# Decay factors of the SSD mixer: cumulative log-decays staged through a DRAM tile and broadcast back, replacing the masked factor matmuls

A Trainium2 kernel in Tile, reviewed for correctness before it was run.

## The reference

~~~python
import math
import jax
import jax.numpy as jnp
from jax import lax
import numpy as np
D_MODEL = 1024
BATCH = 1
SEQ = 1024
DEPTH = 2
D_INNER = 2 * D_MODEL
N_BRANCH = 4
BRANCH_W = D_INNER // N_BRANCH
HGRN_HEADS = 4
RET_HEADS = 4
RET_DECAY_EXP0 = 5.0
ROPE_BASE = 10000.0
SSM_HEAD_DIM = 64
SSM_HEADS = BRANCH_W // SSM_HEAD_DIM
SSM_GROUPS = 2
SSM_STATE = 128
SSM_CONV = 4
SSM_CONV_CH = BRANCH_W + 2 * SSM_GROUPS * SSM_STATE
SSM_DT_MIN = 0.001
SSM_DT_MAX = 0.1
GLA_HEADS = 4
GLA_KEY_W = BRANCH_W // 2
GLA_LOWRANK = 16
GLA_GATE_TEMP = 16.0
CHUNK = 64
EPS = 1e-6
IN_SPLITS = (
    BRANCH_W, BRANCH_W, BRANCH_W, BRANCH_W,
    BRANCH_W, BRANCH_W, BRANCH_W, BRANCH_W,
    BRANCH_W, SSM_CONV_CH, SSM_HEADS,
    GLA_KEY_W, GLA_KEY_W, BRANCH_W, BRANCH_W, GLA_LOWRANK,
)
IN_PROJ_W = 8 * BRANCH_W + BRANCH_W + SSM_CONV_CH + SSM_HEADS + 2 * GLA_KEY_W + 2 * BRANCH_W + GLA_LOWRANK
kernel_name = 'hybrid_parallel_heads_decoder'
def rmsnorm(x, g):
    xf = x.astype(jnp.float32)
    y = xf * lax.rsqrt(jnp.mean(xf * xf, axis=-1, keepdims=True) + EPS)
    return (y * g.astype(jnp.float32)).astype(x.dtype)
def group_rmsnorm(y, g, n_groups):
    b, l, w = y.shape
    yf = y.astype(jnp.float32).reshape(b, l, n_groups, w // n_groups)
    yf = yf * lax.rsqrt(jnp.mean(yf * yf, axis=-1, keepdims=True) + EPS)
    return (yf.reshape(b, l, w) * g.astype(jnp.float32)).astype(y.dtype)
def to_heads(t, n_heads):
    b, l, w = t.shape
    return t.reshape(b, l, n_heads, w // n_heads).transpose(0, 2, 1, 3)
def from_heads(t):
    b, h, l, d = t.shape
    return t.transpose(0, 2, 1, 3).reshape(b, l, h * d)
def to_chunks(t):
    b, h, l = t.shape[:3]
    return jnp.moveaxis(t.reshape(b, h, l // CHUNK, CHUNK, *t.shape[3:]), 2, 0)
def from_chunks(t):
    n, b, h, c, d = t.shape
    return jnp.moveaxis(t, 0, 2).reshape(b, h, n * c, d)
def chunked_scalar_decay(q, k, v, log_a):
    out_dtype = v.dtype
    q, k, v, log_a = (t.astype(jnp.float32) for t in (q, k, v, log_a))
    b, h, _, dk = q.shape
    dv = v.shape[-1]
    causal = jnp.tril(jnp.ones((CHUNK, CHUNK), dtype=bool))
    def step(state, inp):
        qc, kc, vc, ac = inp
        cum = jnp.cumsum(ac, axis=-1)
        rel = jnp.where(causal, cum[..., :, None] - cum[..., None, :], -jnp.inf)
        scores = jnp.einsum('bhtd,bhsd->bhts', qc, kc) * jnp.exp(rel)
        o = (jnp.einsum('bhts,bhsv->bhtv', scores, vc)
             + jnp.einsum('bhtd,bhdv->bhtv', qc * jnp.exp(cum)[..., None], state))
        k_to_end = kc * jnp.exp(cum[..., -1:] - cum)[..., None]
        state = (state * jnp.exp(cum[..., -1])[..., None, None]
                 + jnp.einsum('bhsd,bhsv->bhdv', k_to_end, vc))
        return state, o
    state0 = jnp.zeros((b, h, dk, dv), jnp.float32)
    _, o = lax.scan(step, state0, (to_chunks(q), to_chunks(k), to_chunks(v), to_chunks(log_a)))
    return from_chunks(o).astype(out_dtype)
def chunked_vector_decay(q, k, v, log_f):
    out_dtype = v.dtype
    q, k, v, log_f = (t.astype(jnp.float32) for t in (q, k, v, log_f))
    b, h, _, dk = q.shape
    dv = v.shape[-1]
    causal = jnp.tril(jnp.ones((CHUNK, CHUNK), dtype=bool))[..., None]
    def step(state, inp):
        qc, kc, vc, fc = inp
        cum = jnp.cumsum(fc, axis=-2)
        rel = jnp.where(causal, cum[..., :, None, :] - cum[..., None, :, :], -jnp.inf)
        scores = jnp.einsum('bhtd,bhsd,bhtsd->bhts', qc, kc, jnp.exp(rel))
        o = (jnp.einsum('bhts,bhsv->bhtv', scores, vc)
             + jnp.einsum('bhtd,bhdv->bhtv', qc * jnp.exp(cum), state))
        k_to_end = kc * jnp.exp(cum[..., -1:, :] - cum)
        state = (state * jnp.exp(cum[..., -1, :])[..., None]
                 + jnp.einsum('bhsd,bhsv->bhdv', k_to_end, vc))
        return state, o
    state0 = jnp.zeros((b, h, dk, dv), jnp.float32)
    _, o = lax.scan(step, state0, (to_chunks(q), to_chunks(k), to_chunks(v), to_chunks(log_f)))
    return from_chunks(o).astype(out_dtype)
def causal_depthwise_conv(u, w, bias):
    y = lax.conv_general_dilated(
        u, w[:, None, :].astype(u.dtype), window_strides=(1,),
        padding=[(SSM_CONV - 1, 0)], dimension_numbers=('NWC', 'WIO', 'NWC'),
        feature_group_count=u.shape[-1])
    return y + bias.astype(u.dtype)
def rotary(t):
    d = t.shape[-1]
    l = t.shape[2]
    inv_freq = ROPE_BASE ** (-jnp.arange(0, d, 2, dtype=jnp.float32) / d)
    ang = jnp.arange(l, dtype=jnp.float32)[:, None] * inv_freq[None, :]
    cos, sin = jnp.cos(ang), jnp.sin(ang)
    tf = t.astype(jnp.float32)
    t1, t2 = tf[..., : d // 2], tf[..., d // 2:]
    return jnp.concatenate([t1 * cos - t2 * sin, t1 * sin + t2 * cos], axis=-1).astype(t.dtype)
def hgrn2_branch(q_in, f_in, i_in, g_in, lower_bound, onorm_g):
    q = to_heads(jax.nn.silu(q_in), HGRN_HEADS)
    lb = lower_bound.astype(jnp.float32)
    log_f = jnp.logaddexp(jnp.log(lb), jnp.log1p(-lb) + jax.nn.log_sigmoid(f_in.astype(jnp.float32)))
    k = -jnp.expm1(log_f)
    o = chunked_vector_decay(q, to_heads(k, HGRN_HEADS), to_heads(i_in, HGRN_HEADS),
                             to_heads(log_f, HGRN_HEADS))
    return group_rmsnorm(from_heads(o), onorm_g, HGRN_HEADS) * jax.nn.silu(g_in)
def retention_branch(q_in, k_in, v_in, g_in, onorm_g):
    dk = BRANCH_W // RET_HEADS
    q = rotary(to_heads(q_in, RET_HEADS))
    k = rotary(to_heads(k_in, RET_HEADS)) * (dk ** -0.5)
    b, _, l, _ = q.shape
    log_gamma = jnp.log1p(-jnp.exp2(-(RET_DECAY_EXP0 + jnp.arange(RET_HEADS, dtype=jnp.float32))))
    log_a = jnp.broadcast_to(log_gamma[None, :, None], (b, RET_HEADS, l))
    o = chunked_scalar_decay(q, k, to_heads(v_in, RET_HEADS), log_a)
    return group_rmsnorm(from_heads(o), onorm_g, RET_HEADS) * jax.nn.silu(g_in)
def ssd_branch(z_in, xbc_in, dt_in, conv_w, conv_b, dt_bias, a_log, d_skip, norm_g):
    xbc = jax.nn.silu(causal_depthwise_conv(xbc_in, conv_w, conv_b))
    xs, bmat, cmat = jnp.split(xbc, [BRANCH_W, BRANCH_W + SSM_GROUPS * SSM_STATE], axis=-1)
    b, l, _ = xs.shape
    heads_per_group = SSM_HEADS // SSM_GROUPS
    def group_to_heads(m):
        m = m.reshape(b, l, SSM_GROUPS, SSM_STATE).transpose(0, 2, 1, 3)
        return jnp.repeat(m, heads_per_group, axis=1)
    dt = jax.nn.softplus(dt_in.astype(jnp.float32) + dt_bias.astype(jnp.float32)).transpose(0, 2, 1)
    a = -jnp.exp(a_log.astype(jnp.float32))
    xh = to_heads(xs, SSM_HEADS).astype(jnp.float32)
    y = chunked_scalar_decay(group_to_heads(cmat), group_to_heads(bmat),
                             xh * dt[..., None], dt * a[None, :, None])
    y = y + d_skip.astype(jnp.float32)[None, :, None, None] * xh
    y = from_heads(y).astype(z_in.dtype) * jax.nn.silu(z_in)
    return group_rmsnorm(y, norm_g, SSM_GROUPS)
def gla_branch(q_in, k_in, v_in, g_in, lr_in, w_gk2, b_gk2, onorm_g):
    dk = GLA_KEY_W // GLA_HEADS
    gk = jnp.einsum('blr,rk->blk', lr_in, w_gk2) + b_gk2
    log_f = jax.nn.log_sigmoid(gk.astype(jnp.float32)) / GLA_GATE_TEMP
    q = to_heads(q_in, GLA_HEADS) * (dk ** -0.5)
    o = chunked_vector_decay(q, to_heads(k_in, GLA_HEADS), to_heads(v_in, GLA_HEADS),
                             to_heads(log_f, GLA_HEADS))
    return group_rmsnorm(from_heads(o), onorm_g, GLA_HEADS) * jax.nn.silu(g_in)
def setup_inputs(seed: int = 0) -> dict:
    key = jax.random.key(seed)
    ks = jax.random.split(key, 20)
    f32 = jnp.float32
    def nrm(k, shape, scale):
        return scale * jax.random.normal(k, shape, f32)
    def gain(k, shape):
        return 1.0 + 0.01 * jax.random.normal(k, shape, f32)
    dt = jnp.exp(jax.random.uniform(ks[11], (DEPTH, SSM_HEADS), f32,
                                    math.log(SSM_DT_MIN), math.log(SSM_DT_MAX)))
    return {
        'x': jax.random.normal(ks[0], (BATCH, SEQ, D_MODEL), f32),
        'c': jax.random.normal(ks[1], (BATCH, D_MODEL), f32),
        'w_ada': nrm(ks[2], (DEPTH, D_MODEL, 3 * D_MODEL), 0.5 * D_MODEL ** -0.5),
        'b_ada': nrm(ks[3], (DEPTH, 3 * D_MODEL), 0.01),
        'norm_g': gain(ks[4], (DEPTH, D_MODEL)),
        'w_in': nrm(ks[5], (DEPTH, D_MODEL, IN_PROJ_W), D_MODEL ** -0.5),
        'hgrn_lb_logits': nrm(ks[6], (DEPTH, BRANCH_W), 0.1),
        'hgrn_onorm_g': gain(ks[7], (DEPTH, BRANCH_W)),
        'ret_onorm_g': gain(ks[8], (DEPTH, BRANCH_W)),
        'ssm_conv_w': nrm(ks[9], (DEPTH, SSM_CONV, SSM_CONV_CH), SSM_CONV ** -0.5),
        'ssm_conv_b': nrm(ks[10], (DEPTH, SSM_CONV_CH), 0.01),
        'ssm_dt_bias': dt + jnp.log(-jnp.expm1(-dt)),
        'ssm_a_log': jnp.log(jax.random.uniform(ks[12], (DEPTH, SSM_HEADS), f32, 1.0, 16.0)),
        'ssm_d': gain(ks[13], (DEPTH, SSM_HEADS)),
        'ssm_norm_g': gain(ks[14], (DEPTH, BRANCH_W)),
        'gla_w_gk2': nrm(ks[15], (DEPTH, GLA_LOWRANK, GLA_KEY_W), GLA_LOWRANK ** -0.5),
        'gla_b_gk2': nrm(ks[16], (DEPTH, GLA_KEY_W), 0.01),
        'gla_onorm_g': gain(ks[17], (DEPTH, BRANCH_W)),
        'w_out': nrm(ks[18], (DEPTH, D_INNER, D_MODEL), D_INNER ** -0.5),
        'final_g': gain(ks[19], (D_MODEL,)),
    }
def reference(x, c, w_ada, b_ada, norm_g, w_in, hgrn_lb_logits, hgrn_onorm_g, ret_onorm_g,
              ssm_conv_w, ssm_conv_b, ssm_dt_bias, ssm_a_log, ssm_d, ssm_norm_g,
              gla_w_gk2, gla_b_gk2, gla_onorm_g, w_out, final_g):
    c_act = jax.nn.silu(c)
    lb_cum = jnp.cumsum(jax.nn.softmax(hgrn_lb_logits.astype(jnp.float32), axis=0), axis=0)
    lower_bounds = lb_cum - lb_cum[0]
    split_at = [int(s) for s in np.cumsum(IN_SPLITS)[:-1]]
    for layer in range(DEPTH):
        mod = c_act @ w_ada[layer] + b_ada[layer]
        shift, scale, gate = jnp.split(mod[:, None, :], 3, axis=-1)
        h = rmsnorm(x, norm_g[layer]) * (1.0 + scale) + shift
        proj = jnp.einsum('bld,de->ble', h, w_in[layer])
        (aq, af, ai, ag, rq, rk, rv, rg, mz, mxbc, mdt,
         gq, gk, gv, gg, glr) = jnp.split(proj, split_at, axis=-1)
        y_a = hgrn2_branch(aq, af, ai, ag, lower_bounds[layer], hgrn_onorm_g[layer])
        y_b = retention_branch(rq, rk, rv, rg, ret_onorm_g[layer])
        y_c = ssd_branch(mz, mxbc, mdt, ssm_conv_w[layer], ssm_conv_b[layer], ssm_dt_bias[layer],
                         ssm_a_log[layer], ssm_d[layer], ssm_norm_g[layer])
        y_d = gla_branch(gq, gk, gv, gg, glr, gla_w_gk2[layer], gla_b_gk2[layer], gla_onorm_g[layer])
        y = jnp.concatenate([y_a, y_b, y_c, y_d], axis=-1)
        x = x + gate * jnp.einsum('ble,ed->bld', y, w_out[layer])
    return rmsnorm(x, final_g)
_first_inputs = setup_inputs
def setup_inputs(seed=0):
    import zlib
    import numpy as np
    out = dict(_first_inputs(seed))
    spreads = {}
    factors = {'b_ada': 4.221,
     'norm_g': 8.0,
     'hgrn_lb_logits': 8.0,
     'hgrn_onorm_g': 200.0,
     'ret_onorm_g': 200.0,
     'ssm_conv_b': 200.0,
     'ssm_d': 200.0,
     'ssm_norm_g': 200.0,
     'gla_b_gk2': 45.799,
     'gla_onorm_g': 200.0,
     'final_g': 186.418}
    for name, (base, spread) in spreads.items():
        noise = np.random.default_rng([zlib.crc32(name.encode()), seed]).standard_normal(out[name].shape)
        drawn = base * np.exp(spread * noise) if base else spread * noise
        out[name] = jnp.asarray(drawn.astype(out[name].dtype))
    for name, factor in factors.items():
        out[name] = (out[name] * factor).astype(out[name].dtype)
    return out
_narrow_inputs = setup_inputs
def setup_inputs(seed=0):
    out = dict(_narrow_inputs(seed))
    wider = {'hgrn_onorm_g': 6.86,
     'ret_onorm_g': 7.31,
     'ssm_d': 12.0,
     'ssm_norm_g': 12.0,
     'gla_onorm_g': 6.93,
     'final_g': 6.44}
    for name, times in wider.items():
        mean = out[name].mean()
        out[name] = (mean + times * (out[name] - mean)).astype(out[name].dtype)
    return out
_drawn_inputs = setup_inputs
def setup_inputs(seed=0):
    import zlib
    import numpy as np
    out = dict(_drawn_inputs(seed))
    spreads = {}
    factors = {'ssm_d': 30.894, 'ssm_norm_g': 3.054}
    for name, (base, spread) in spreads.items():
        noise = np.random.default_rng([zlib.crc32(name.encode()), seed]).standard_normal(out[name].shape)
        drawn = base * np.exp(spread * noise) if base else spread * noise
        out[name] = jnp.asarray(drawn.astype(out[name].dtype))
    for name, factor in factors.items():
        out[name] = (out[name] * factor).astype(out[name].dtype)
    return out
~~~

## The kernel before

This version passed the check below.

Parts that the change does not touch are left out, as marked.

~~~python
from collections import deque
from contextlib import ExitStack
import numpy as np
import concourse.bacc as bacc
import concourse.bass as bass
import concourse.tile as tile
from concourse import mybir
from concourse.bass_utils import run_bass_kernel_spmd
F32 = mybir.dt.float32
F32R = mybir.dt.float32r
I32 = mybir.dt.int32
U8 = mybir.dt.uint8
BF16 = mybir.dt.bfloat16
AF = mybir.ActivationFunctionType
ALU = mybir.AluOpType
MUL, ADD, SUB = ALU.mult, ALU.add, ALU.subtract
PSUM = bass.MemoryType.PSUM
P = 128
D = 1024
KT = D // P
L = 1024
NT = L // P
DEPTH = 2
EPS = 1e-6
C = 128
NC = L // C
RSQRT_SEED = 0x5F3759DF
LEVELS = (1, 2, 4, 8, 16)
AQ, AFG, AI, AG = 0, 512, 1024, 1536
RQ, RK, RV, RG = 2048, 2560, 3072, 3584
MZ, MX, MDT = 4096, 4608, 5632
GQ, GK, GV, GG, GLR = 5640, 5896, 6152, 6664, 7176
NDL = 24
F_UNITS, T_UNITS = {}, {}
F_COLS, T_COLS = [], []
def _f(name, col):
    F_UNITS[name] = len(F_COLS)
    F_COLS.append(col)
def _t(name, c0, c1):
    T_UNITS[name] = len(T_COLS)
    T_COLS.append((c0, c1))
for _h in range(4):
    _f(("aq", _h), AQ + 128 * _h)
# ... lines 44 to 59 left out
COLS, NCOLS = {}, 0
# ... lines 61 to 74 left out
ROWS, NROWS = {}, 0
# ... lines 76 to 85 left out
CST, NCST = {}, 0
def _cst(name, n):
    global NCST
    CST[name] = (NCST, n)
    NCST += n
_cst("ident", P)
_cst("upper", P)
_cst("ones", P)
_cst("rmask", 4 * P)
_cst("rke", 4)
_cst("reps", 4)
def shape_constants():
    i = np.arange(P)
    out = np.zeros((P, NCST), np.float64)
    def put(name, a):
        o, n = CST[name]
        out[:, o : o + n] = np.asarray(a).reshape(P, n)
    put("ident", np.eye(P))
    put("upper", i[:, None] <= i[None, :])
    put("ones", np.ones((P, P)))
    log_gamma = np.log1p(-np.exp2(-(5.0 + np.arange(4))))
    dk = 128.0 ** -0.5
    causal = (i[:, None] <= i[None, :]).astype(np.float64)
    grow = np.exp(-log_gamma[None, :] * (i[:, None] + 1))
    put("rmask", causal[:, None, :] * grow[:, :, None] * dk)
    put("rke", np.exp(log_gamma[None, :] * (C - 1 - i[:, None])) * dk)
    put("reps", EPS * grow * grow)
    inv_freq = (10000.0 ** (-np.arange(0, 128, 2, dtype=np.float32) / np.float32(128))).astype(np.float32)
    ang = np.arange(L, dtype=np.float32)[:, None] * inv_freq[None, :]
    ang = ang.reshape(NT, P, 64).transpose(1, 0, 2).astype(np.float64)
    rot = np.stack([np.cos(ang), np.sin(ang)], axis=1).reshape(P, 2 * NT * 64)
    return out.astype(np.float32), rot.astype(np.float32), [float(np.exp(g * C)) for g in log_gamma]
def level_masks():
    r = np.arange(P) % 32
    parts = [np.broadcast_to((r[:, None] == np.arange(32)[None, :])[:, None, :], (P, NC, 32))]
    for h in LEVELS:
        u = np.arange(16)
        t = (u // h) * 2 * h + h + u % h
        ok = (r[:, None] // (2 * h) == t[None, :] // (2 * h)) & (r[:, None] % (2 * h) < h)
        parts.append(np.broadcast_to(ok[:, None, :], (P, NC, 16)))
    return np.ascontiguousarray(np.concatenate([p.reshape(P, -1) for p in parts], axis=1).astype(np.float32))
def hybrid_trunk(ctx, nc, tc, t_in, out, gamma_c):
    vec, act, gp, pe = nc.vector, nc.scalar, nc.gpsimd, nc.tensor
    SL = 512
    cst = ctx.enter_context(tc.tile_pool(name="cst", bufs=1))
    wp = ctx.enter_context(tc.tile_pool(name="wp", bufs=4))
    big = ctx.enter_context(tc.tile_pool(name="big", bufs=11))
    mid = ctx.enter_context(tc.tile_pool(name="mid", bufs=5))
    yp = ctx.enter_context(tc.tile_pool(name="yp", bufs=4))
    sml = ctx.enter_context(tc.tile_pool(name="sml", bufs=4))
    pp = ctx.enter_context(tc.tile_pool(name="pp", bufs=4, space=PSUM))
    pm = ctx.enter_context(tc.tile_pool(name="pm", bufs=1, space=PSUM))
    seq = [0]
    def nm(s):
        seq[0] += 1
        return f"{s}_{seq[0]}"
    def big_t():
        return big.tile([P, 1024], F32, tag="b4", name=nm("b4"))
    def mid_t(n=512):
        return mid.tile([P, 512], F32, tag="b2", name=nm("b2"))[:, :n]
    def sm_t(tag, n, bufs=4, w=None):
        return sml.tile([P, w or n], F32, tag=tag, bufs=bufs, name=nm(tag))[:, :n]
    def ps_proj():
        return pp.tile([P, 512], F32, tag="pp", name=nm("pp"))
    def ps_mix(tag, bufs=1):
        return pm.tile([P, 512], F32, tag=tag, bufs=bufs, name=nm(tag))
    ready, spare, since = deque(), deque(), [0]
    def fill(ns):
        while ns > 0 and ready:
            try:
                d = next(ready[0])
            except StopIteration:
                ready.popleft()
                continue
            ns -= d
            since[0] += d
            if spare and since[0] >= 2500:
                since[0] = 0
                next(spare[0], None)
    def drain(*gens):
        while any(g in ready for g in gens):
            fill(1)
    def add(gen):
        ready.append(gen)
        return gen
    def run(mix):
        for ns in mix:
            fill(ns)
    cs = cst.tile([P, NCST], F32, name="cs")
    nc.scalar.dma_start(cs, t_in["cst"])
    cols = cst.tile([P, NCOLS], F32, name="cols")
    nc.sync.dma_start(cols, t_in["cols"])
    mk = cst.tile([P, 2 * (NC * 32 + 5 * NC * 16)], U8, name="mk")
    def k_(name, sub=None):
        o, n = CST[name]
        return cs[:, o : o + n]
    def col(name, j=None):
        o, n = COLS[name]
        return cols[:, o : o + n] if j is None else cols[:, o + j : o + j + 1]
    ident, upper, ones = k_("ident"), k_("upper"), k_("ones")
    after_r = cst.tile([P, P], F32R, name="after_r")
    vec.tensor_tensor(after_r, ones, upper, SUB)
    after = after_r.bitcast(F32)
    xs = cst.tile([P, NT, D], F32, name="xs")
    hh = [cst.tile([P, KT, 512], F32R, name=f"hh{i}") for i in range(2)]
    hl = [cst.tile([P, KT, 512], F32R, name=f"hl{i}") for i in range(2)]
    gate_b = cst.tile([P, D], F32, name="gate_b")
    ATs = [cst.tile([P, NC, C], F32, name=f"at{i}") for i in range(2)]
    Ds = cst.tile([P, 2 * NC * 32], F32, name="dg")
    gp.memset(Ds, 0.0)
    for i in range(2):
        gp.memset(ATs[i], 0.0)
    mhalf = cst.tile([P, 8], F32, name="mhalf")
    gp.memset(mhalf, -0.5)
    def rsqrt_of(ss, n, scale, eps):
        t = sm_t("rt", n, w=8)
        gp.tensor_scalar(t, ss, scale, eps, MUL, ADD)
        r = sm_t("ry", n, w=8)
        gp.tensor_tensor(r, t, mhalf[:, 0:n], ALU.pow)
        return r
    def bc(ap, shape):
        return ap.to_broadcast(shape)
    c_act = cst.tile([P, KT], F32, name="c_act")
    act.activation(c_act, col("c"), AF.Silu)
    gs = [cst.tile([P, KT], F32, name=f"gs{i}") for i in range(DEPTH)]
    sh = [cst.tile([P, KT], F32, name=f"sh{i}") for i in range(DEPTH)]
    def ada_sum(l, c0, n, out_):
        acc = big_t()[:, :n]
        out_.append(acc)
        for k in range(KT):
            for c in range(0, n, 512):
                w = wp.tile([P, 512], F32, tag="wa", bufs=1, name=nm("wa"))
                nc.sync.dma_start(w, t_in["w_ada"][l, k * P : (k + 1) * P, c0 + c : c0 + c + 512])
                ada_step(acc[:, c : c + 512], w, k)
                yield
    def ada_step(acc, w, k):
        if k == 0:
            vec.tensor_scalar(acc, w, c_act[:, 0:1], None, MUL)
        else:
            vec.scalar_tensor_tensor(acc, w, c_act[:, k : k + 1], acc, MUL, ADD)
    def columns_of(acc):
        n = acc.shape[1] // P
        ps = ps_mix("sc", 2)
        for j in range(n):
            pe.matmul(ps[:, j : j + 1], acc[:, j * P : (j + 1) * P], ones[:, 0:1], start=True, stop=True)
        return ps[:, 0:n]
    def set_shift(l, sums, k0=0):
        k = slice(k0, k0 + sums.shape[1])
        vec.tensor_tensor(sh[l][:, k], sums, col(("bsh", l))[:, k], ADD)
    def set_scale(l, sums, k0=0):
        k = slice(k0, k0 + sums.shape[1])
        vec.tensor_tensor(gs[l][:, k], sums, col(("bsc", l))[:, k], ADD)
        vec.scalar_tensor_tensor(gs[l][:, k], gs[l][:, k], 1.0, col(("ng", l))[:, k], ADD, MUL)
    def set_gate(l, acc):
        o, n = ROWS[("bg", l)]
        for i in range(2):
            s = slice(i * 512, i * 512 + 512)
            bgr = mid_t()
            nc.sync.dma_start(bgr, t_in["rows"][:, o + i * 512 : o + i * 512 + 512].partition_broadcast(P))
            ps = ps_mix("sc", 2)
            pe.matmul(ps, ones, acc[:, s], start=True, stop=True)
            vec.tensor_tensor(gate_b[:, s], ps, bgr, ADD)
    lb1 = cst.tile([P, 4], F32, name="lb1")
    om1 = cst.tile([P, 4], F32, name="om1")
    def lower_bounds():
# ... lines 251 to 253 left out
        e = sm_t("lbe", 8, bufs=1)
        vec.tensor_tensor(e[:, 0:4], lg[:, 0:4], mx, SUB)
        vec.tensor_tensor(e[:, 4:8], lg[:, 4:8], mx, SUB)
        act.activation(e, e, AF.Exp)
        s = sm_t("lbs", 4, bufs=1)
        vec.tensor_tensor(s, e[:, 0:4], e[:, 4:8], ADD)
        vec.reciprocal(s, s)
        vec.tensor_tensor(lb1, e[:, 4:8], s, MUL)
        vec.tensor_scalar(om1, lb1, -1.0, 1.0, MUL, ADD)
    def sum_squares(m, ss):
        junk = mid.tile([P, 1024], BF16, tag="b2", name=nm("junk"))
        act.activation(junk, xs[:, m, :], AF.Square, accum_out=ss)
    def squares(ms):
        ss = sm_t("ss", len(ms), w=8)
        for i, m in enumerate(ms):
            sum_squares(m, ss[:, i : i + 1])
        return ss
    def over_rms(ms, ss, engs=(gp,)):
        r = rsqrt_of(ss, len(ms), 1.0 / D, EPS)
        out_ = []
        for i, m in enumerate(ms):
            out_.append(big_t() if m < NT - 1 else gate_b)
            eng = engs[i % len(engs)]
            if eng is act:
                act.activation(out_[i], xs[:, m, :], AF.Copy, scale=r[:, i : i + 1])
            else:
                eng.tensor_scalar(out_[i], xs[:, m, :], r[:, i : i + 1], 0.0, MUL, ADD)
        return out_
    def columns(xr):
        xT = [big_t().rearrange("p (k t) -> p k t", k=2) for _ in range(KT // 2)]
        for j in range(4):
            for q in range(2):
                ps = ps_proj()
                for k in range(4):
                    pe.transpose(ps[:, k * P : (k + 1) * P], xr[j][:, (4 * q + k) * P : (4 * q + k + 1) * P], ident)
                for i in range(2):
                    act.copy(xT[2 * q + i][:, :, j * P : (j + 1) * P],
                             ps[:, 256 * i : 256 * i + 256].rearrange("p (k t) -> p k t", k=2))
        return [xT[k // 2][:, k % 2, :] for k in range(KT)]
    def modulated(l, half, xr=None, xT=None):
        for k in range(KT):
            if xT is not None:
                v = src = xT[k]
            else:
                v, src = mid_t(), ps_mix("sc", 2)
                for j in range(4):
                    pe.transpose(src[:, j * P : (j + 1) * P], xr[j][:, k * P : (k + 1) * P], ident)
            act.activation(v, src, AF.Identity, bias=sh[l][:, k : k + 1], scale=gs[l][:, k : k + 1])
            hi = hh[half][:, k, :]
            act.copy(hi, v)
            (gp if xT is not None and k%2 else vec).tensor_tensor(hl[half][:, k, :], v, hi.bitcast(F32), SUB)
            yield
    def split(raw, n, eng=vec):
        hi = wp.tile([P, SL], F32R, tag="hi", name=nm("whi"))[:, :n]
        lo = wp.tile([P, SL], F32R, tag="lo", name=nm("wlo"))[:, :n]
        act.copy(hi, raw)
        eng.tensor_tensor(lo, raw, hi.bitcast(F32), SUB)
        return hi, lo
    def raw_t(n):
        return wp.tile([P, SL], F32, tag="raw", bufs=2, name=nm("raw"))[:, :n]
    def load_f(l, name, s, eng=vec):
        raw = raw_t(512)
        nc.sync.dma_start(raw, t_in["wf"][l, F_UNITS[name]][:, s * 512 : (s + 1) * 512])
        return split(raw, 512, eng)
    def step_f(w, ps, half, k):
# ... lines 319 to 333 left out
    def first_f(l, names, evacs, order, mods, w, known=(KT, KT), first={}, made=0):
        pss = [[ps_proj(), ps_proj()] for _ in names]
        for n, (half, k) in enumerate(order):
            for f in first.get(n, ()):
                f()
            while made < min(n + 3, len(order)) and order[made][1] < known[order[made][0]]:
                next(mods[order[made][0]])
                made += 1
            for i, name in enumerate(names):
                if (i, k // 4) not in w:
                    w[(i, k // 4)] = load_f(l, name, k // 4)
# ... lines 345 to 347 left out
    def proj_t(l, name, evac):
        src = t_in["wt"][l, T_UNITS[name]]
        pss = [ps_proj() for _ in range(4)]
        for s in range(4):
            raw = raw_t(512)
            nc.sync.dma_start(raw, src[:, s * 512 : (s + 1) * 512])
            hi, lo = split(raw, 512)
            for k in (2 * s, 2 * s + 1):
# ... lines 356 to 367 left out
    def proj_t_wide(l, name, evac, extra):
        src = t_in["wt"][l, T_UNITS[name]].rearrange("p (k c) -> p k c", k=KT)
        sx = t_in["wdl"][l].rearrange("p (k c) -> p k c", k=KT)
        W = 256 + NDL
        sl = []
        for k0 in (0, 3, 6):
# ... lines 374 to 378 left out
            hi = big.tile([P, 1024], F32R, tag="b4", name=nm("whi"))[:, : n * W]
            lo = big.tile([P, 1024], F32R, tag="b4", name=nm("wlo"))[:, : n * W]
# ... lines 381 to 402 left out
    def to_feature_major(l, y, kt, half, apart=False):
# ... lines 404 to 411 left out
        if apart:
            b = big.tile([P, 1024], F32R, tag="b4", name=nm("y"))
            hi, lo = b[:, 0:512], b[:, 512:1024]
        else:
            hi = yp.tile([P, 512], F32R, tag="yh", name=nm("yh"))
            lo = yp.tile([P, 512], F32R, tag="yl", name=nm("yl"))
# ... lines 418 to 421 left out
    def head_norm_gate(po, gt, half, eps):
        ss = sm_t("ss", 4, w=8)
        for c in range(4):
            junk = sml.tile([P, 256], BF16, tag="junk", bufs=1, name=nm("junk"))[:, :P]
# ... lines 426 to 431 left out
    def vector_scores(Q, Kt, f, nh, tiles, Dg, decay):
# ... lines 433 to 447 left out
        T = f
# ... lines 449 to 452 left out
        for li, h in enumerate((1, 2, 4, 8, 16, 32, 64)):
# ... lines 454 to 495 left out
            T = Tn
# ... lines 497 to 526 left out
    def scan(l, kt, AT, q_at, ke_at, v, gt, decay, eps, apart=False, between=None):
        S = None
        y = [None, None]
        for half in range(2):
# ... lines 531 to 541 left out
            for i, c in enumerate(cs_):
                if S is not None:
                    pe.matmul(po[:, i, :], q_at(c), S, start=False, stop=True, skip_group_check=True)
                if c < NC - 1:
# ... lines 546 to 550 left out
                    S = Sn
# ... lines 552 to 614 left out
    def gla_gates(l, dl, wg, fs):
# ... lines 616 to 626 left out
        for p in range(2):
            f, m_ = big_t(), big_t()
            fs.append(f)
            mn.append(m_)
            b = col(("bgk", l), p)
            for half in range(2):
                s = slice(half * 512, half * 512 + 512)
                ps = ps_mix("sc", 2)
                pe.matmul(ps, wg[:, p * P : (p + 1) * P], lrT[half], start=True, stop=True)
                vec.tensor_scalar(m_[:, s], ps, b, 0.0, ADD, ALU.min)
                vec.scalar_tensor_tensor(f[:, s], m_[:, s], 2.0, ps, MUL, SUB)
                yield 700
        for p, f in enumerate(fs):
            act.activation(f, f, AF.Exp, bias=nb[:, p : p + 1])
        for f in fs:
            act.activation(f, f, AF.Ln, bias=1.0)
        for f, m_ in zip(fs, mn):
            vec.tensor_tensor(f, m_, f, SUB)
        for f in fs:
            act.activation(f, f, AF.Exp, scale=1.0 / 16.0)
        yield 8000
    def gla_qk(l, p, u):
        def ev_q(half, ps):
            if half == 0:
                u["Q"] = [big_t().rearrange("p (e t) -> p e t", e=2) for _ in range(2)]
                for q in u["Q"]:
                    gp.memset(q[64:128, 0, :], 0.0)
                    gp.memset(q[0:64, 1, :], 0.0)
            act.copy(u["Q"][half][0:64, 0, :], ps[0:64, :])
            act.copy(u["Q"][half][64:128, 1, :], ps[64:128, :])
# ... lines 657 to 669 left out
    def gla_scan(l, p, heads, between):
        u = heads[0]
        T = u["T"][0]
        own = [slice(64 * e, 64 * e + 64) for e in range(2)]
        S = [None]
        for half in range(2):
            cs_ = range(half * 4, half * 4 + 4)
            pos = [ps.rearrange("p (c v) -> p c v", c=4) for ps in (ps_mix("po"), ps_mix("sc", 2))]
            for i, c in enumerate(cs_):
                for e in range(2):
                    pe.matmul(pos[e][:, i, :], ATs[e][:, c, :], heads[e]["v"][:, c, :], start=(i == 0),
                              stop=(c == 0), skip_group_check=True)
            yield 200
            pk = ps_mix("ms").rearrange("p (c v) -> p c v", c=4)
            for i, c in enumerate(cs_):
                if c < NC - 1:
                    for e in range(2):
                        pe.matmul(pk[own[e], i, :], u["ke"][:, c, own[e]], heads[e]["v"][:, c, :], start=True, stop=True)
            for i, c in enumerate(cs_):
                if c < NC - 1:
                    Sn = sm_t("st", P, bufs=4)
                    if S[c] is None:
                        vec.tensor_copy(Sn, pk[:, i, :])
                    else:
                        vec.scalar_tensor_tensor(Sn, S[c], T[:, c : c + 1], pk[:, i, :], MUL, ADD)
                    S.append(Sn)
            yield 3500
            for i, c in enumerate(cs_):
                if c > 0:
                    for e in range(2):
                        pe.matmul(pos[e][:, i, :], u["Q"][c // 4][own[e], e, (c % 4) * C : (c % 4 + 1) * C],
                                  S[c][own[e], :], start=False, stop=True, skip_group_check=True)
            y = [head_norm_gate(pos[e], heads[e]["g"], half, 64.0 * EPS) for e in range(2)]
            if half:
# ... lines 704 to 708 left out
    def ret_tables():
        rt = big_t()
        nc.sync.dma_start(rt, t_in["rot"])
        return (rt[:, 0:512].rearrange("p (m d) -> p m d", m=NT), rt[:, 512:1024].rearrange("p (m d) -> p m d", m=NT))
    def ret_qk(l, h, tables, u):
# ... lines 714 to 716 left out
        def ev(j, ps):
# ... lines 718 to 724 left out
            for qk in ("q", "k"):
                x1, x2 = u[qk][:, ms_, 0:64], u[qk][:, ms_, 64:128]
                t = mid_t().rearrange("p (i m d) -> p i m d", i=4, m=2)
                vec.tensor_tensor(t[:, 0], x1, c2, MUL)
                vec.tensor_tensor(t[:, 1], x2, s2, MUL)
                vec.tensor_tensor(t[:, 2], x1, s2, MUL)
                vec.tensor_tensor(t[:, 3], x2, c2, MUL)
                gp.tensor_tensor(u[qk][:, ms_, 0:64], t[:, 0], t[:, 1], SUB)
                gp.tensor_tensor(u[qk][:, ms_, 64:128], t[:, 2], t[:, 3], ADD)
        yield from proj_t(l, ("rqk", h), ev)
    def ret_mix(l, h, u, between=None):
        AT = ATs[h % 2]
        QT, KTt = big_t(), big_t()
        for half in range(2):
            for src, dst, tag in ((u["q"], QT, "sc"), (u["k"], KTt, ("ms", "po")[half])):
                ps = ps_mix(tag, 2 if tag == "sc" else 1)
                for i in range(4):
                    pe.transpose(ps[:, i * P : (i + 1) * P], src[:, half * 4 + i, :], ident)
                act.copy(dst[:, half * 512 : half * 512 + 512], ps)
        o, _ = CST["rke"]
# ... lines 745 to 750 left out
        for half in range(2):
            ps = ps_mix("sc", 2)
            for i in range(4):
                c = half * 4 + i
                pe.matmul(ps[:, i * P : (i + 1) * P], KTt[:, c * C : (c + 1) * C], QT[:, c * C : (c + 1) * C],
                          start=True, stop=True)
            vec.tensor_tensor(AT[:, half * 4 : half * 4 + 4, :], ps.rearrange("p (c t) -> p c t", c=4),
                              bc(rm.unsqueeze(1), [P, 4, P]), MUL)
            yield 200
        yield 600
        yield from scan(l, 4 + h, AT, lambda c: QT[:, c * C : (c + 1) * C], lambda c: ke[:, c, :], u["v"], u["g"],
                        lambda c: gamma_c[h], cs[:, oe + h : oe + h + 1], h >= 2, between)
    def ssd_steps(l, dl, st):
        def rowb(name, n):
            t = sm_t("rb" + str(name[0]), n, bufs=1)
            o, _ = ROWS[name]
            nc.sync.dma_start(t, t_in["rows"][:, o : o + n].partition_broadcast(P))
            return t
        def t64(tag):
            return sm_t(tag, 64, bufs=1)
        dtb, al, dsk = rowb(("dtb", l), 8), rowb(("alog", l), 8), rowb(("dsk", l), 8)
        act.activation(al, al, AF.Exp)
        tmp = mid_t()
        v, e, q, r = (tmp[:, 64 * i : 64 * i + 64] for i in range(4))
        v3 = v.rearrange("p (c h) -> p c h", c=NC)
        vec.tensor_tensor(v3, dl[:, :, 0:8], bc(dtb.unsqueeze(1), [P, NC, 8]), ADD)
        vec.scalar_tensor_tensor(e, v, -1.0, v, MUL, ALU.max)
        act.activation(e, e, AF.Exp, scale=-1.0)
        vec.tensor_scalar(q, e, 2.0, None, ADD)
        vec.reciprocal(q, q)
        vec.tensor_tensor(e, e, q, MUL)
        vec.tensor_tensor(q, e, e, MUL)
        vec.tensor_scalar(r, q, 2.0 / 17.0, 2.0 / 15.0, MUL, ADD)
        for n in (13, 11, 9, 7, 5, 3, 1):
            vec.tensor_tensor(r, r, q, MUL)
            vec.tensor_scalar(r, r, 2.0 / n, None, ADD)
        vec.tensor_tensor(r, r, e, MUL)
        dt = t64("dt")
        vec.scalar_tensor_tensor(dt, v, 0.0, r, ALU.max, ADD)
        la = tmp[:, 256:320]
        vec.scalar_tensor_tensor(la.rearrange("p (c h) -> p c h", c=NC), dt.rearrange("p (c h) -> p c h", c=NC), -1.0,
                                 bc(al.unsqueeze(1), [P, NC, 8]), MUL, MUL)
        yield 12000
        ps = ps_mix("ms")
        pe.matmul(ps[:, 0:64], upper, la, start=True, stop=True)
        pe.matmul(ps[:, 64:128], after, la, start=True, stop=True)
        pe.matmul(ps[:, 128:192], ones, la, start=True, stop=True)
        ex = sm_t("dx", 192, bufs=1)
        act.activation(ex, ps[:, 0:192], AF.Exp)
        lah = sml.tile([P, 64], F32R, tag="lah", bufs=1, name=nm("lah"))
        vec.tensor_copy(lah, la)
        lal = t64("lal")
        vec.tensor_tensor(lal, la, lah.bitcast(F32), SUB)
        w = t64("dw")
        vec.tensor_tensor(w, ex[:, 64:128], dt, MUL)
        def v3_(a):
            return a.rearrange("p (c h) -> p c h", c=NC)
        st.update(dt=v3_(dt), la=(v3_(lah.bitcast(F32)), v3_(lal)), ec=v3_(ex[:, 0:64]), w=v3_(w),
                  dec=v3_(ex[:, 128:192]), dsk=dsk)
    def conv(l, ch, u, name):
        o, _ = COLS[("cw", l)]
        w = [cols[:, o + ch * 4 + j : o + ch * 4 + j + 1] for j in range(4)]
        t = []
        def ev(half, ps):
            if half == 0:
                t.append(big_t())
                u[name] = big_t()
            raw, acc = t[0], u[name]
            s = slice(half * 512, half * 512 + 512)
            act.copy(raw[:, s], ps)
            act.activation(acc[:, s], ps, AF.Identity, bias=col(("cb", l), ch), scale=w[3])
            if half == 1:
                for d in (1, 2, 3):
                    vec.scalar_tensor_tensor(acc[:, d:], raw[:, : L - d], w[3 - d], acc[:, d:], MUL, ADD)
                act.activation(acc, acc, AF.Silu)
        return ev
    def to_token_major(u, src, name):
        dst = big_t()
        for half in range(2):
            ps = ps_proj()
            for i in range(4):
                c = half * 4 + i
                pe.transpose(ps[:, i * P : (i + 1) * P], u[src][:, c * C : (c + 1) * C], ident)
            act.copy(dst[:, half * 512 : half * 512 + 512], ps)
            yield 430
        u[name] = dst.rearrange("p (c d) -> p c d", c=NC)
    def ssd_bc(l, g, u):
        yield from proj_f(l, ("mb", g), conv(l, 4 + g, u, "B"))
        yield from proj_f(l, ("mc", g), conv(l, 6 + g, u, "C"))
    def ssd_xz(l, g, u):
        yield from proj_f(l, ("mx", g, 0), conv(l, 2 * g, u, "f0"))
        yield from to_token_major(u, "B", "Bt")
        yield from proj_f(l, ("mx", g, 1), conv(l, 2 * g + 1, u, "f1"))
        yield from to_token_major(u, "f0", "x0")
        def ev(j, ps):
            if j == 0:
                u["z"] = vg_tiles()
            for i in range(2):
                act.activation(u["z"][i][:, 2 * j : 2 * j + 2, :], ps[:, :, i * 128 : i * 128 + 128], AF.Silu)
        yield from proj_t(l, ("mz", g), ev)
        yield from to_token_major(u, "f1", "x1")
    def ssd_mix(l, g, u, st, between):
        hs = slice(4 * g, 4 * g + 4)
        x = (u["x0"], u["x1"])
        M, pls = {}, {}
        def scores(half):
            ps = ps_mix("sc", 2)
            for i in range(4):
                c = half * 4 + i
                pe.matmul(ps[:, i * P : (i + 1) * P], u["B"][:, c * C : (c + 1) * C], u["C"][:, c * C : (c + 1) * C],
                          start=True, stop=True)
            M[half] = mid_t().rearrange("p (c t) -> p c t", c=4)
            vec.tensor_tensor(M[half], ps.rearrange("p (c t) -> p c t", c=4), bc(upper.unsqueeze(1), [P, 4, P]), MUL)
        def factors(c):
            lvs = []
            for part in st["la"]:
                lv = mid.tile([P, 512], F32R, tag="b2", name=nm("lv"))
                gp.tensor_tensor(lv.rearrange("p (h t) -> p h t", h=4), bc(upper.unsqueeze(1), [P, 4, P]),
                                 bc(part[:, c, hs].unsqueeze(2), [P, 4, P]), MUL)
                lvs.append(lv)
            return lvs
        def decays(c, lvs):
            pl = ps_mix("sc", 2)
            for i_, lv in enumerate(lvs):
                pe.matmul(pl, after_r, lv, start=(i_ == 0), stop=(i_ == 1))
            A = mid_t().rearrange("p (h t) -> p h t", h=4)
            act.activation(A, pl.rearrange("p (h t) -> p h t", h=4), AF.Exp)
            vec.tensor_tensor(A, A, bc(M[c // 4][:, c % 4, :].unsqueeze(1), [P, 4, P]), MUL)
            return A
        def weighted(c):
            xdt = sm_t("s1", 256, bufs=5)
            xd = sm_t("s1", 256, bufs=5)
            xw = sm_t("s1", 256, bufs=5) if c < NC - 1 else None
            for dst, by in ((xdt, "dt"), (xw, "w"), (xd, "dsk")):
                for j in range(2):
                    if dst is None:
                        continue
                    hj = slice(4 * g + 2 * j, 4 * g + 2 * j + 2)
                    sc_ = st[by][:, hj] if by == "dsk" else st[by][:, c, hj]
                    gp.tensor_tensor(dst[:, j * 128 : j * 128 + 128].rearrange("p (h d) -> p h d", h=2),
                                     x[j][:, c, :].rearrange("p (h d) -> p h d", h=2),
                                     bc(sc_.unsqueeze(2), [P, 2, 64]), MUL)
            return xdt, xw, xd
        S = None
        y = {}
        ss = {}
        scores(0)
        lvs = factors(0)
        yield 3500
        nxt = decays(0, lvs)
        lvs = factors(1)
        xs_ = weighted(0)
        yield 2000
        for c in range(NC):
            half, i = c // 4, c % 4
            if i == 0:
                y[half] = big_t()
                ss[half] = sm_t("ss", 4, w=8)
            A, (xdt, xw, xd) = nxt, xs_
            if c == 6:
                between()
            if c == 3:
                scores(1)
            if c < NC - 1:
                nxt = decays(c + 1, lvs)
                if c < NC - 2:
                    lvs = factors(c + 2)
                xs_ = weighted(c + 1)
            yield 1500
            po = ps_mix("po")
            for h in range(4):
                pe.matmul(po[:, h * 64 : h * 64 + 64], A[:, h, :], xdt[:, h * 64 : h * 64 + 64],
                          start=True, stop=True)
            if S is not None:
                pe.matmul(po[:, 256:512], u["C"][:, c * C : (c + 1) * C], S, start=True, stop=True)
            if c < NC - 1:
                pk = ps_mix("ms")
                pe.matmul(pk[:, 0:256], u["Bt"][:, c, :], xw, start=True, stop=True)
                Sn = sm_t("st2", 256, bufs=2)
                if S is None:
                    vec.tensor_copy(Sn, pk[:, 0:256])
                else:
                    vec.tensor_tensor(Sn.rearrange("p (h d) -> p h d", h=4), S.rearrange("p (h d) -> p h d", h=4),
                                      bc(st["dec"][:, c, hs].unsqueeze(2), [P, 4, 64]), MUL)
                    vec.tensor_tensor(Sn, Sn, pk[:, 0:256], ADD)
            yc = y[half][:, i * 256 : i * 256 + 256]
            vec.tensor_tensor(yc, po[:, 0:256], xd, ADD)
            if S is not None:
                yi = sm_t("s1", 256, bufs=5)
                vec.tensor_tensor(yi.rearrange("p (h d) -> p h d", h=4),
                                  po[:, 256:512].rearrange("p (h d) -> p h d", h=4),
                                  bc(st["ec"][:, c, hs].unsqueeze(2), [P, 4, 64]), MUL)
                vec.tensor_tensor(yc, yc, yi, ADD)
            if c < NC - 1:
                S = Sn
# ... lines 946 to 948 left out
            junk = sml.tile([P, 256], BF16, tag="junk", bufs=1, name=nm("junk"))
            act.activation(junk, yc, AF.Square, accum_out=ss[half][:, i : i + 1])
            yield 1500
            if i == 3:
                r = rsqrt_of(ss[half], 4, 1.0 / 256.0, EPS)
                for j in range(2):
                    yield 5500 if j == 0 else 1000
                    yn = y[half].rearrange("p (c e d) -> p c e d", c=4, e=2)[:, :, j, :]
                    for i_ in range(4):
                        vec.tensor_scalar(yn[:, i_, :], yn[:, i_, :], r[:, i_ : i_ + 1], None, MUL)
                    yield 1500
                    to_feature_major(l, yn, 8 + 2 * g + j, half)
    def out_w(l, kts, nh):
        w = []
        for kt in kts:
            raw = raw_t(512)
            nc.sync.dma_start(raw, t_in["w_out"][l, kt * P : (kt + 1) * P, nh * 512 : (nh + 1) * 512])
            gp.tensor_tensor(raw, raw, gate_b[:, nh * 512 : (nh + 1) * 512], MUL)
            w.append(split(raw, 512))
        return w
    def out_unit(l, kts, w, m, nh):
# ... lines 970 to 979 left out
        xv = xs[:, m, nh * 512 : (nh + 1) * 512]
        vec.tensor_tensor(xv, xv, ps, ADD)
        yield 640
    def out_proj(l, kts):
        for nh in range(2):
            w = out_w(l, kts, nh)
            for m in range(NT):
                yield from out_unit(l, kts, w, m, nh)
    def out_tiles(l, kts, w, ms, after):
        if not w:
            w.extend(out_w(l, kts, nh) for nh in range(2))
        for m in ms:
            for nh in range(2):
                for ns in out_unit(l, kts, w[nh], m, nh):
                    yield ns
                after(m, nh)
    fin = {}
    def final_gain():
        if "fg" not in fin:
            fin["fg"] = big_t()
            o, n = ROWS["fg"]
            nc.sync.dma_start(fin["fg"], t_in["rows"][:, o : o + n].partition_broadcast(P))
        return fin["fg"]
    def scaled_squares(xv, ss):
        junk = mid.tile([P, 1024], BF16, tag="b2", name=nm("junk"))[:, : xv.shape[1]]
        act.activation(junk, xv, AF.Square, scale=D ** -0.5, accum_out=ss)
    def final_scale(m, r):
        yo = big_t()
        vec.scalar_tensor_tensor(yo, xs[:, m, :], r, final_gain(), MUL, MUL)
        nc.sync.dma_start(out[m * P : (m + 1) * P, :], yo)
    def final_rms(t, more):
        r = sm_t("ry", 1, w=8)
        gp.tensor_scalar(r, t, more, None, ADD)
        gp.tensor_tensor(r, r, mhalf[:, 0:1], ALU.pow)
        return r
    def final_after(m, nh):
# ... lines 1016 to 1030 left out
        if nh == 0:
            fin["t"] = sm_t("rt", 1, w=8)
            gp.tensor_scalar(fin["t"], ss, EPS, None, ADD)
            return
        final_scale(m - 1, fin["r"])
        r = final_rms(ss, fin["t"])
        vec.tensor_scalar(y[:, 0:512], y[:, 0:512], r, None, MUL)
        act.activation(y[:, 512:D], y[:, 512:D], AF.Copy, scale=r)
        nc.sync.dma_start(out[m * P : (m + 1) * P, 0:512], y[:, 0:512])
        nc.scalar.dma_start(out[m * P : (m + 1) * P, 512:D], y[:, 512:D])
    start = tc.manual_schedule(engines={nc.sync.engine})
    start.__enter__()
    dls = [cst.tile([P, NT, NDL], F32, tag="dl", name=f"dl{l}") for l in range(DEPTH)]
    u, w0, acc, known = {}, {}, {}, [0, 0]
    names, evacs = hgrn_f(0, 0, u)
    def ada_piece(i, n=2 * P):
        acc[i] = mid_t(2 * n)
        for k in range(KT):
            w = yp.tile([P, 512], F32, tag=("yh", "yl")[k % 2], name=nm("wa"))
            nc.sync.dma_start(w.rearrange("p (j c) -> p j c", j=2),
                              t_in["w_ada"][0, k * P : (k + 1) * P, 0 : 2 * D]
                              .rearrange("p (j c) -> p j c", j=2)[:, :, i * n : i * n + n])
# ... lines 1053 to 1107 left out
    for l in range(DEPTH):
        more = l + 1 < DEPTH
        dl = dls[l]
        wg = cst.tile([16, 256], F32, tag="wg", name=f"wg{l}")
# ... lines 1112 to 1217 left out
def kernel(**inputs):
# ... lines 1219 to 1266 left out
    t_in = {n: nc.dram_tensor(f"in_{n}", v.shape, mybir.dt.from_np(v.dtype), kind="ExternalInput").ap()
            for n, v in arrays.items()}
    out = nc.dram_tensor("out", (L, D), F32, kind="ExternalOutput").ap()
# ... lines 1270 to 1275 left out
~~~

## The change

The SSD mixer needs exp(cum[t] − cum[s]) per head and chunk. Instead of building masked factors on GpSimd and multiplying them by a triangular matrix in two F32R passes, the code computes cumulative log-decays for all chunks and heads once per layer, measured from the middle of the chunk to keep them small. The head-major copy goes to a DRAM tile and is broadcast over the partitions per chunk, while the negated token-major copy serves as the Exp bias. A fused min-with-one and multiply by the masked scores then gives the weights, taking GpSimd and TensorE work off the critical loop.

~~~diff
--- before.py
+++ after.py
@@ -134,8 +134,9 @@
     yp = ctx.enter_context(tc.tile_pool(name="yp", bufs=4))
     sml = ctx.enter_context(tc.tile_pool(name="sml", bufs=4))
     pp = ctx.enter_context(tc.tile_pool(name="pp", bufs=4, space=PSUM))
     pm = ctx.enter_context(tc.tile_pool(name="pm", bufs=1, space=PSUM))
+    dr = ctx.enter_context(tc.tile_pool(name="dr", bufs=1, space=bass.MemoryType.DRAM))
     seq = [0]
     def nm(s):
         seq[0] += 1
         return f"{s}_{seq[0]}"
@@ -182,11 +183,13 @@
     def col(name, j=None):
         o, n = COLS[name]
         return cols[:, o : o + n] if j is None else cols[:, o + j : o + j + 1]
     ident, upper, ones = k_("ident"), k_("upper"), k_("ones")
-    after_r = cst.tile([P, P], F32R, name="after_r")
-    vec.tensor_tensor(after_r, ones, upper, SUB)
-    after = after_r.bitcast(F32)
+    after = cst.tile([P, P], F32, name="after")
+    vec.tensor_tensor(after, ones, upper, SUB)
+    from_mid = cst.tile([P, P], F32, name="from_mid")
+    vec.tensor_scalar(from_mid[0:64, :], upper[0:64, :], -1.0, None, ADD)
+    vec.tensor_copy(from_mid[64:P, :], upper[64:P, :])
     xs = cst.tile([P, NT, D], F32, name="xs")
     hh = [cst.tile([P, KT, 512], F32R, name=f"hh{i}") for i in range(2)]
     hl = [cst.tile([P, KT, 512], F32R, name=f"hl{i}") for i in range(2)]
     gate_b = cst.tile([P, D], F32, name="gate_b")
@@ -794,19 +797,22 @@
         ps = ps_mix("ms")
         pe.matmul(ps[:, 0:64], upper, la, start=True, stop=True)
         pe.matmul(ps[:, 64:128], after, la, start=True, stop=True)
         pe.matmul(ps[:, 128:192], ones, la, start=True, stop=True)
+        pe.matmul(ps[0:64, 192:320], la, from_mid, start=True, stop=True)
         ex = sm_t("dx", 192, bufs=1)
         act.activation(ex, ps[:, 0:192], AF.Exp)
-        lah = sml.tile([P, 64], F32R, tag="lah", bufs=1, name=nm("lah"))
-        vec.tensor_copy(lah, la)
-        lal = t64("lal")
-        vec.tensor_tensor(lal, la, lah.bitcast(F32), SUB)
+        ncum, cumT = t64("cum"), mid_t(P)[0:64, :]
+        vec.tensor_copy(cumT, ps[0:64, 192:320])
+        pe.transpose(ps[:, 320:384], cumT, ident[0:64, 0:64])
+        vec.tensor_scalar(ncum, ps[:, 320:384], -1.0, None, MUL)
+        cumd = dr.tile([64, P], F32, name=f"cum{l}")
+        nc.sync.dma_start(cumd, cumT)
         w = t64("dw")
         vec.tensor_tensor(w, ex[:, 64:128], dt, MUL)
         def v3_(a):
             return a.rearrange("p (c h) -> p c h", c=NC)
-        st.update(dt=v3_(dt), la=(v3_(lah.bitcast(F32)), v3_(lal)), ec=v3_(ex[:, 0:64]), w=v3_(w),
+        st.update(dt=v3_(dt), ncum=v3_(ncum), cumd=cumd, ec=v3_(ex[:, 0:64]), w=v3_(w),
                   dec=v3_(ex[:, 128:192]), dsk=dsk)
     def conv(l, ch, u, name):
         o, _ = COLS[("cw", l)]
         w = [cols[:, o + ch * 4 + j : o + ch * 4 + j + 1] for j in range(4)]
@@ -861,22 +867,16 @@
                           start=True, stop=True)
             M[half] = mid_t().rearrange("p (c t) -> p c t", c=4)
             vec.tensor_tensor(M[half], ps.rearrange("p (c t) -> p c t", c=4), bc(upper.unsqueeze(1), [P, 4, P]), MUL)
         def factors(c):
-            lvs = []
-            for part in st["la"]:
-                lv = mid.tile([P, 512], F32R, tag="b2", name=nm("lv"))
-                gp.tensor_tensor(lv.rearrange("p (h t) -> p h t", h=4), bc(upper.unsqueeze(1), [P, 4, P]),
-                                 bc(part[:, c, hs].unsqueeze(2), [P, 4, P]), MUL)
-                lvs.append(lv)
-            return lvs
-        def decays(c, lvs):
-            pl = ps_mix("sc", 2)
-            for i_, lv in enumerate(lvs):
-                pe.matmul(pl, after_r, lv, start=(i_ == 0), stop=(i_ == 1))
             A = mid_t().rearrange("p (h t) -> p h t", h=4)
-            act.activation(A, pl.rearrange("p (h t) -> p h t", h=4), AF.Exp)
-            vec.tensor_tensor(A, A, bc(M[c // 4][:, c % 4, :].unsqueeze(1), [P, 4, P]), MUL)
+            r0 = c * 8 + 4 * g
+            nc.scalar.dma_start(A, st["cumd"][r0 : r0 + 4, :].unsqueeze(0).to_broadcast([P, 4, P]))
+            return A
+        def decays(c, A):
+            for h in range(4):
+                act.activation(A[:, h, :], A[:, h, :], AF.Exp, bias=st["ncum"][:, c, 4 * g + h : 4 * g + h + 1])
+            vec.scalar_tensor_tensor(A, A, 1.0, bc(M[c // 4][:, c % 4, :].unsqueeze(1), [P, 4, P]), ALU.min, MUL)
             return A
         def weighted(c):
             xdt = sm_t("s1", 256, bufs=5)
             xd = sm_t("s1", 256, bufs=5)
~~~

## The check

The check is the build for the chip, then a run in the instruction-level simulator with its race detector on. The run must end, and the outputs must be finite and agree with the reference within bounds. The ways it can end:

A. it passes
B. a data race: two accesses to the same memory (SBUF, PSUM or DRAM) that nothing orders, a PSUM bank conflict among them
C. a semaphore race: a wait that different increments can meet, or an increment or clear that is not ordered with a wait and can change what the wait sees
D. deadlock or hang: instructions wait on each other for ever, whether the build finds the cycle, the simulator stops, or the run times out
E. NaN or inf turns up in an output or on the way
F. wrong values: finite, but they differ from the reference by more than the check allows
G. a read of memory that was never written or still holds another tile's data, or an access out of bounds
H. the build refuses the kernel: no space, an operand or instruction that the hardware rules do not allow, or a check of the builder such as low-precision accumulation
I. the chip stops the program with an error

## The review, before the run

**Algebra and layout.** Rows 0–63 of `from_mid` hold `upper - 1`, that is −(r > t), and rows 64–127 hold `upper`. The product with `la` is therefore cum[t] − cum[63], and the offset cancels in every difference. `la` is laid out `(c h)`, so row `c * 8 + 4 * g + h` of `cumd` and column `[c, 4g+h]` of `ncum` belong to the same chunk and head. Safe.

**PSUM.** `ps` is one bank. Columns 0:192, 192:320 and 320:384 are disjoint. Each is a single `start=True, stop=True` product or a transpose, so clearing the written-bits loses no partial sum. The ACT read, the DVE reads and the later PE write share the bank, and Tile orders same-bank accesses within a tensor. The transpose takes [64,128] with a 64×64 identity to [128,64], all fp32. Only `ps[0:64, 192:320]` is read from the half-height product, so nothing unwritten is read.

**DRAM tile.** `cumd` is written by `nc.sync.dma_start(cumd, cumT)` and read by the broadcast in `factors`. It is a pool tile, so the read waits for the write. Each layer makes its own tile, `cum{l}`. The source is [128 at step 0, 4, 128], and the destination `A` is contiguous per partition. Safe.

**Slots of `b2` (5).** Before, a trip held M, A(c), two `lv` and A(c+1), which is five. Now it holds M, A(c), A(c+1) and A(c+2), which is four. At c = 3, M[0] is already dead when M[1] is made. `cumT` adds one short-lived tile in `ssd_steps`, and its copy depends on nothing later. No cycle found.

**Space.** `from_mid` adds 512 B per partition, dropping `lah` saves 256 B, and `cum` replaces `lal`. The net is +256 B in an SBUF that the visible tiles already nearly fill. This cannot be closed completely because parts are left out.

**Precision.** Cumulative values reach the order of 10^3, where an fp32 ulp is about 1e-4. The reference also subtracts fp32 cumulative sums over 64 steps, so the error should be comparable. Moderate risk.

**Range of the exponential.** This deserves the least trust. The old matrix product gave 0 for t < s, so Exp returned 1 there. The new code has no causal cut before Exp:

`act.activation(A[:, h, :], A[:, h, :], AF.Exp, bias=st["ncum"][:, c, 4 * g + h : 4 * g + h + 1])`

For s > t the argument is the positive sum of dt·|a| over t < r ≤ s. `norm_g` is scaled by 8, so `dt_in` has a standard deviation of about 8. With a bias between about −7 and −2, the mean of softplus is roughly 1.5. Since |a| runs from 1 to 16, a step costs about 1.5 to 25, and a 128-token chunk costs about 200 to 3000. fp32 exp overflows above 88.7. Most entries well below the diagonal therefore become +inf for nearly every head, already in layer 0, chunk 0. Moving the origin to mid-chunk does not help, because the bias restores the full difference.

The next line, `vec.scalar_tensor_tensor(A, A, 1.0, ..., ALU.min, MUL)`, turns inf into 1 before multiplying by the zero of M. No NaN follows from inf·0, and the final values would be right. But the inf is really written to `A` by the activation. A simulator that requires finite results from each instruction stops there. If only the outputs are examined, the clamp saves the kernel. A min with 0 before Exp would remove the doubt; a min with 1 after it does not.

**Others.** `ncum` is one slot per tag and lives through the mixer like the old `lal`. In-place Exp and the in-place product are same-shape elementwise operations. No raw semaphores are used.

Chances: A 0.38, B 0.02, C 0.01, D 0.03, E 0.44, F 0.05, G 0.01, H 0.05, I 0.01.

Forecast: E

## The result

The version produced NaN or inf.

~~~text
NonfiniteError: dt.float32@b2_916_6898_set:[[512, 128], [1, 128]]_acted has 6968 nonfinite elements, 42.529296875%
~~~

## The repair

A later version passed the same check. Against the failing version:

~~~diff
--- before.py
+++ after.py
@@ -795,29 +795,29 @@
                                  bc(al.unsqueeze(1), [P, NC, 8]), MUL, MUL)
         yield 12000
         ps = ps_mix("ms")
         pe.matmul(ps[:, 0:64], upper, la, start=True, stop=True)
         pe.matmul(ps[:, 64:128], after, la, start=True, stop=True)
         pe.matmul(ps[:, 128:192], ones, la, start=True, stop=True)
         pe.matmul(ps[0:64, 192:320], la, from_mid, start=True, stop=True)
         ex = sm_t("dx", 192, bufs=1)
         act.activation(ex, ps[:, 0:192], AF.Exp)
-        ncum, cumT = t64("cum"), mid_t(P)[0:64, :]
+        cum, cumT = t64("cum"), mid_t(P)[0:64, :]
         vec.tensor_copy(cumT, ps[0:64, 192:320])
         pe.transpose(ps[:, 320:384], cumT, ident[0:64, 0:64])
-        vec.tensor_scalar(ncum, ps[:, 320:384], -1.0, None, MUL)
+        vec.tensor_copy(cum, ps[:, 320:384])
         cumd = dr.tile([64, P], F32, name=f"cum{l}")
         nc.sync.dma_start(cumd, cumT)
         w = t64("dw")
         vec.tensor_tensor(w, ex[:, 64:128], dt, MUL)
         def v3_(a):
             return a.rearrange("p (c h) -> p c h", c=NC)
-        st.update(dt=v3_(dt), ncum=v3_(ncum), cumd=cumd, ec=v3_(ex[:, 0:64]), w=v3_(w),
+        st.update(dt=v3_(dt), cum=v3_(cum), cumd=cumd, ec=v3_(ex[:, 0:64]), w=v3_(w),
                   dec=v3_(ex[:, 128:192]), dsk=dsk)
     def conv(l, ch, u, name):
         o, _ = COLS[("cw", l)]
         w = [cols[:, o + ch * 4 + j : o + ch * 4 + j + 1] for j in range(4)]
         t = []
         def ev(half, ps):
             if half == 0:
                 t.append(big_t())
                 u[name] = big_t()
@@ -868,20 +868,22 @@
             M[half] = mid_t().rearrange("p (c t) -> p c t", c=4)
             vec.tensor_tensor(M[half], ps.rearrange("p (c t) -> p c t", c=4), bc(upper.unsqueeze(1), [P, 4, P]), MUL)
         def factors(c):
             A = mid_t().rearrange("p (h t) -> p h t", h=4)
             r0 = c * 8 + 4 * g
             nc.scalar.dma_start(A, st["cumd"][r0 : r0 + 4, :].unsqueeze(0).to_broadcast([P, 4, P]))
             return A
         def decays(c, A):
             for h in range(4):
-                act.activation(A[:, h, :], A[:, h, :], AF.Exp, bias=st["ncum"][:, c, 4 * g + h : 4 * g + h + 1])
-            vec.scalar_tensor_tensor(A, A, 1.0, bc(M[c // 4][:, c % 4, :].unsqueeze(1), [P, 4, P]), ALU.min, MUL)
+                act.activation(A[:, h, :], A[:, h, :], AF.Relu, scale=-1.0,
+                               bias=st["cum"][:, c, 4 * g + h : 4 * g + h + 1])
+            act.activation(A, A, AF.Exp, scale=-1.0)
+            vec.tensor_tensor(A, A, bc(M[c // 4][:, c % 4, :].unsqueeze(1), [P, 4, P]), MUL)
             return A
         def weighted(c):
             xdt = sm_t("s1", 256, bufs=5)
             xd = sm_t("s1", 256, bufs=5)
             xw = sm_t("s1", 256, bufs=5) if c < NC - 1 else None
             for dst, by in ((xdt, "dt"), (xw, "w"), (xd, "dsk")):
                 for j in range(2):
                     if dst is None:
                         continue
~~~

## Why

**The fault.** The activation in `decays` takes an exponential before the causal cut:

`act.activation(A[:, h, :], A[:, h, :], AF.Exp, bias=st["ncum"][:, c, 4 * g + h : 4 * g + h + 1])`

`factors` has filled `A` with cum[t] along the free axis, the same on every partition. `ncum` holds −cum[s] per partition s. The argument is cum[t] − cum[s].

Since `la` is never positive, cum falls with the token. For t ≥ s the argument is at most 0, up to rounding. For t < s it is the sum of dt·|a| over t < r ≤ s, which is positive and grows with the distance. fp32 exp overflows above about 88.7.

The mid-chunk origin of `from_mid` does not limit this, because both terms carry the same offset and it cancels in the difference.

The old code could not overflow here. It summed `upper[r,t] * la[r]` against `ones - upper`, so only r with s < r ≤ t contributed. For t < s no r qualifies, the argument was 0, and Exp gave 1.

**The message.** The refused write covers `[[512, 128], [1, 128]]`: 128 partitions with a row of 512, and 128 elements in each. That is one head slice `A[:, h, :]` of a `b2` tile. The broadcast DMA and the fused multiply both write all 512 columns.

The count is 6968 of 128 × 128 = 16384, which is 42.529296875 %. The region t < s has 128 · 127 / 2 = 8128 elements. The 1160 finite ones fit a band just below the diagonal: nine diagonals hold 1107 elements and ten hold 1225. If they form such a band, that puts the loss per step near 88.7 / 9.5, or about 9, on average. This lies within what `norm_g` × 8 and |a| between 1 and 16 allow.

The following `ALU.min` with 1.0 would turn inf into 1 before the zero of M multiplies it. The simulator objects to the intermediate write, so the clamp comes too late.

**The repair.** The line that cures it is

`act.activation(A[:, h, :], A[:, h, :], AF.Relu, scale=-1.0,`

with `bias=st["cum"]...`. It forms max(cum[s] − cum[t], 0), the size of the decay on the causal side and 0 elsewhere. The next line, `act.activation(A, A, AF.Exp, scale=-1.0)`, then sees an argument of at most 0 and returns at most about 1. For t < s it gives 1, and M supplies the zero. This bounds the value by construction, as the old code did, so it is a cure and does not merely hide the report.

Replacing `ncum` by `cum`, with `vec.tensor_copy(cum, ps[:, 320:384])`, is the sign change that the Relu form needs. Changing the last multiply to a plain `tensor_tensor` drops a clamp that has become redundant. The DRAM tile, the transpose, `from_mid` and the slot counts are unchanged between the failing and the passing version, so they did not cause this failure.

**Not settled.** The message does not say which layer, group, chunk or head the tile belongs to. Whether the failing version's final outputs would have been right is not run.

## On a chip

Probably no harm, but nothing shown runs it on a chip. In the Trainium skill, "ScalarE activation tables: per-element evaluation and per-set limits" says that inputs at or above a function's high threshold take a saturation cubic, and "ScalarE: Activation LUTs" says that Exp maps +Inf to +Inf; neither gives Exp's result for large finite inputs. By the code, either inf or a large finite value would become 1 under `ALU.min` and then 0 under the mask.

## The review in hindsight

The review named the cause and chose the right letter. The deciding step was to ask what the argument of Exp is where the mask will later give zero: "The new code has no causal cut before Exp". It then put numbers on dt·|a| from the input scales and compared the sums with 88.7. It also saw that the mid-chunk origin cancels, and that a clamp after Exp protects the result but not the written value.

One claim holds less well for the slowest heads: "Most entries well below the diagonal therefore become +inf for nearly every head". At its own lowest rate of 1.5 per step the limit is reached only after about 59 steps. That leaves roughly 68 · 69 / 2 = 2346 of 8128 elements, under a third. The reported head lost 6968, about 86 %, so it decays well above that lowest rate, though about 9 per step lies in the lower half of the review's range of 1.5 to 25. One head with any overflow was enough for the forecast.

The 0.38 left on passing rested on whether intermediate writes are examined. Entry E of the check, "in an output or on the way", already said that an inf on the way counts, and the run confirms it for this activation's write.

## What to carry to other kernels

When a masked sum is replaced by a difference of cumulative sums, work out the argument of Exp on the side that the mask will discard, using the real input scales over the whole chunk. Clamp the argument before the exponential, since a min or a zero mask afterwards leaves an inf already written, and the simulator refuses that write. Moving the origin of the cumulative sum to mid-chunk can shrink the largest term but leaves the difference as large as before.
